# Convolution mixer, attention and two SwiGLU feed-forward blocks with Strassen-Winograd products

A Trainium2 kernel in Tile, and a series of changes to it. Each change is traced through the code, then its result is given.

The kernel runs a gated convolution block, a SwiGLU block, attention with relative bias and a second SwiGLU block over a 1024 by 1024 activation held as eight `X` tiles. Large products use seven Winograd sub-products per unit, with each operand split into a high and a low `F32R` part. `unit_order` fixes the order of the sub-products; `ensure` and `load_raw` make weight splits and load weight slabs ahead of it. TensorE accumulates in eight `bank` slots, ScalarE and VectorE make splits, sums and evacuations, and 41 `page` slots hold activations, slabs and operands. The framework derives all waits from the tile accesses, while `tc.manual_schedule()` keeps the written order of each engine.

## The inputs

The reference program's inputs, by name, type and shape:

~~~text
x: float32 [1, 1024, 1024]
mix_norm: float32 [2, 1024]
ffn_norm: float32 [2, 1024]
final_norm: float32 [1024]
conv_w_in: float32 [1, 1024, 3072]
conv_kernel: float32 [1, 3, 1024]
conv_w_out: float32 [1, 1024, 1024]
attn_w_qkv: float32 [1, 1024, 3072]
attn_w_out: float32 [1, 1024, 1024]
rel_bias: float32 [32, 16]
ffn_w_gate: float32 [2, 1024, 2816]
ffn_w_up: float32 [2, 1024, 2816]
ffn_w_down: float32 [2, 2816, 1024]
~~~

## The kernel

This version passes the check below. Parts that the changes do not touch are left out, as marked.

~~~python
import math
from itertools import chain
from contextlib import ExitStack
import numpy as np
import concourse.bass as bass
import concourse.tile as tile
from concourse import bass_isa, mybir
from concourse._compat import with_exitstack
F32 = mybir.dt.float32
F32R = mybir.dt.float32r
AF = mybir.ActivationFunctionType
ALU = mybir.AluOpType
PSUM = bass.MemoryType.PSUM
DRAM = bass.MemoryType.DRAM
S = 1024
D = 1024
DF = 2816
H = 16
KT = D // 128
FT = DF // 128
HALF = 512
NPAIR = H // 2
EPS = 1e-6
NEG = -1e30
NBUCKET = 32
MAXDIST = 2048
WINOGRAD = (1, 2, 6, 5, 7, 3, 4)
DEEP, DEEPER = (2, 4), 10
def paired(pairs, chunk, tiles):
    order = [f for c in range(0, pairs, chunk) for a in range(2) for f in range(2 * c + a, 2 * (c + chunk), 2)]
    return order + list(range(2 * pairs, tiles))
FFN_PAIRS, FFN_CHUNK = 9, 3
CONV_PAIRS, CONV_CHUNK, CO = 0, 1, 4
CONV = "conv"
PAGES = 41
SOFT = 4
FIN0 = 2
AO_WIDE = 5
AO = 5
DEEP_ORDER = (1, 2, 5, 6, 7, 3, 4)
A1, E1 = 23, 31
A2, E2 = 95, 7
N1, N2 = A1 * E1, A2 * E2
L1 = 15 * A1 + 16
L2 = 3 * A2 + 64
G0 = N1
G3 = G0 + N2
NG = G3 + 64
def t5_bucket(dist):
    exact = NBUCKET // 2
    df = np.maximum(dist, 1).astype(np.float32)
    large = exact + (np.log(df / np.float32(exact)) / np.float32(math.log(MAXDIST / exact))
                     * np.float32(NBUCKET - exact)).astype(np.int32)
    return np.where(dist < exact, dist, np.minimum(large, NBUCKET - 1))
def bucket_rows():
    oh = np.zeros((NBUCKET + 1, NG), np.float32)
    def put(col, steps, dilation, ok):
        oh[t5_bucket(np.array(steps * dilation))[()] if ok else NBUCKET, col] = 1.0
# ... lines 59 to 66 left out
    for a in range(64):
        put(G3 + 63 - a, a, 16, True)
    return oh
def view(t, off, dims):
    return bass.AP(tensor=t.tensor, offset=t.offset + off, ap=[t.ap[0]] + [list(d) for d in dims])
@with_exitstack
def trunk(ctx: ExitStack, tc: tile.TileContext, x, gains_in, cwi, ck, cwo, wqkv, wo, relb,
          wg, wu, wd, oneh, ident, out):
    nc = tc.nc
    consts = ctx.enter_context(tc.tile_pool(name="consts", bufs=1))
    pages = ctx.enter_context(tc.tile_pool(name="pages", bufs=1))
    psum = ctx.enter_context(tc.tile_pool(name="psum", bufs=8, space=PSUM))
    dram = ctx.enter_context(tc.tile_pool(name="dram", bufs=1, space=DRAM))
    ctx.enter_context(tc.manual_schedule())
    def page(name, dt=F32):
        return pages.tile([128, 1024], dt, name=name, tag="page", bufs=PAGES)
    scope = {}
    def half_page(name, dt=F32):
        return scope["pool"].tile([128, 512], dt, name=name, tag="half", bufs=scope["halves"])
    def bank():
        return psum.tile([128, 512], F32, name="bank", tag="bank")
    def half(h):
        return slice(h * HALF, (h + 1) * HALF)
    gains = consts.tile([128, 5, KT], F32)
    less = consts.tile([128, 5, KT], F32)
    taps = consts.tile([128, KT, 3], F32)
    ones = consts.tile([128, 128], F32)
    eye = consts.tile([128, 128], F32)
    eps = consts.tile([128, 1], F32)
    scratch = consts.tile([128, 1], F32)
    zcol = consts.tile([128, 2, 1], F32)
    def split(src, dst=None, eng=nc.vector):
        w = src.shape[1]
        if dst is None:
# ... lines 101 to 112 left out
    def load_raw(upto):
        while raw_state[0] < min(upto + 1, len(raw_src)):
            i = raw_state[0]
            raw_tile[i] = page("raw")
            nc.sync.dma_start(raw_tile[i][:, :raw_src[i].shape[1]], raw_src[i])
            raw_state[0] += 1
    def get_raw(i, ahead=2):
        load_raw(i + ahead)
        return raw_tile[i]
    def ensure(upto):
        while op_state[0] < min(upto + 1, len(ops)):
            key = ops[op_state[0] + 1][0] if op_state[0] + 1 < len(ops) else None
            if key in sums_of:
                sums_of.pop(key)()
            made[op_state[0]] = ops[op_state[0]][1]()
            op_state[0] += 1
    def take(key, ahead=1):
        i = op_state[1]
        assert ops[i][0] == key, (ops[i][0], key)
        ensure(i + ahead)
        op_state[1] += 1
        return made.pop(i)
    def add_slab(key, src):
        i = len(raw_src)
        raw_src.append(src)
        ops.append((key, lambda: split(get_raw(i)[:, :src.shape[1]])))
    def add_pair(u, rows, w, eng, upto, low=()):
        t = {}
        def combo(a, b, op):
            c = half_page("combo")[:, :w]
            eng.tensor_tensor(out=c, in0=a, in1=b, op=op)
            return c
        def raw(m, n, h):
            load_raw(upto(m))
            return raw_tile[rows[n]][:, h * w:h * w + w]
        def summed(m):
            if m not in t:
                if m == 7:
                    t[7] = combo(raw(7, 0, 0), raw(7, 1, 0), ALU.subtract)
                elif m == 3:
                    t[3] = combo(raw(3, 0, 1), t[6], ALU.subtract)
                else:
                    t[5] = combo(raw(6, 1, 0), raw(6, 1, 1), ALU.add)
                    t[6] = combo(t[5], raw(6, 0, 0), ALU.subtract)
            return t[m]
        def part(m):
            if m in (1, 2, 4):
                src = raw(m, *{1: (0, 0), 2: (0, 1), 4: (1, 1)}[m])
            else:
                src = summed(m) if m == 6 else (summed(m), t.pop(m))[0]
            return split(src, None, nc.vector)
        combos[u] = summed
        sums_of.update({("m", u, m): lambda m=m: summed(m) for m in (6, 7, 3)})
        return {m: (("m", u, m), lambda m=m: part(m)) for m in WINOGRAD}
    def add_deep(unit, key, u, rows, upto):
        sums, shared = {m: {} for m in DEEP}, {}
        def block(m, v, h):
            return raw_tile[rows[v][m // 4]][:, HALF + h * 256:HALF + h * 256 + 256]
        def sums_of(j, m):
            t, x = sums[m], lambda v, h: block(m, v, h)
# ... lines 173 to 180 left out
        def source(m, i):
            return block(m, *{1: (0, 0), 2: (0, 1), 4: (1, 1)}[i]) if i in (1, 2, 4) else sums[m].pop(i)
# ... lines 183 to 186 left out
                          nc.vector)
                    for j, m in enumerate(DEEP)]
        def early(op):
            w = op()
            run(*[sums_of(j, m) for j, m in enumerate(DEEP)])
            return w
        name, op = unit[5]
        unit[5] = name, lambda: early(op)
        unit.update({DEEPER + i: (("deep", (key, u), i), lambda i=i: part(i)) for i in WINOGRAD})
    def unit_order(nu, conv):
        order = [(0, 1), (1, 1), (0, 2), (1, 2), (2, 1), (2, 2), (3, 1)]
        if conv:
            order += [(0, 6), (1, 6), (3, 2)] + [(u, m) for m in (7, 5, 4, 3) for u in (0, 1)]
            order += [(2, 6), (2, 5), (2, 7)]
        else:
            order += [(3, 2)] + [(u, m) for m in (6, 7, 4, 5, 3) for u in (0, 1)] + [(2, 6), (2, 5), (2, 7)]
        order += [(3, 6), (2, 4), (2, 3), (3, 5), (3, 7), (4, 1)] + [(4, 2)] * conv + [(3, 4), (3, 3)]
        if not conv:
            for u in range(4, nu, 2):
                order += [(u, 6), (u, 5), (u, 7), (u + 1, 1), (u, 3), (u + 1, 6), (u + 1, 5), (u + 1, 7)]
                deep = [(u + 1, DEEPER + i) for i in DEEP_ORDER]
                order += deep[:4] + [(u + 1, 3), deep[4]] + [(u + 2, 1)] * (u + 2 < nu) + deep[5:]
            return order
        for u in range(4, nu - 1):
            order += [(u, 6), (u, 5), (u, 7), (u + 1, 1), (u + 1, 2), (u, 4), (u, 3)]
        u = nu - 1
        return order + [(u, m) for m in (6, 5, 7, 4, 3)]
    def add_units(key, nu, column):
        units, slabs, base = [], {}, len(raw_src)
        raw_base[key] = base
        for u in range(nu):
            rows = ((0, 1), (2, 5), (3, 6), (4, 7))[u] if u < 4 else (2 * u, 2 * u + 1)
            for n in range(2):
                slabs[rows[n]] = column(u, n)
            if u < 4 or key == CONV:
                a = ((2, 5), (3, 7), (4, 7), (4, 9))[u] if u < 4 else (2 * u + 3, 2 * u + 3)
                ahead = {m: a[m > 2] for m in WINOGRAD}
                if key != CONV and u < 2:
                    ahead = ({1: 2, 2: 3, 6: 4, 7: 5, 4: 5, 5: 5, 3: 5}, {1: 3, 2: 4, 6: 5, 7: 5, 4: 6, 5: 6, 3: 7})[u]
            elif u % 2:
                ahead = {m: 2 * u + 1 for m in WINOGRAD}
            else:
                ahead = {m: 2 * u + a for m, a in {1: 0 if u > 4 else 3, 6: 1, 5: 2, 7: 3, 3: 3}.items()}
            units.append(add_pair((key, u), [base + r for r in rows], HALF,
                                  nc.vector,
                                  lambda m, a=ahead: base + a[m],
                                  {0: (5, 4), 1: (2, 5, 4), 2: (1, 2)}.get(u, ()) if key == CONV else ()))
            if key != CONV and u > 4 and u % 2:
                add_deep(units[u], key, u, [[base + r - 2 * (1 - v) for r in rows] for v in range(2)],
                         lambda i, u=u: base + 2 * u + {1: 1, 2: 1, 3: 3, 4: 3}.get(i, 2))
        raw_src.extend(slabs[r] for r in range(2 * nu))
        ops.extend(units[u][m] for u, m in unit_order(nu, key == CONV))
    def add_down(key, w, pairs, chunk, last):
        for c in range(0, pairs, chunk):
            cols = slice(c * 256, (c + chunk) * 256)
            for n in range(0, KT, 4):
                r = len(raw_src)
                raw_src.extend(w[n + b][:, cols] for b in range(4))
                two = [add_pair((key, c, n + b), (r + b, r + b + 1), chunk * 128,
                                nc.vector,
                                lambda m, r=r: r + (3, 3, 6, 6, 4, 4, 5)[m - 1],
                                (1, 2, 6) if key == CONV and n == 0 else ()) for b in (0, 2)]
                ops.extend(t[m] for m in WINOGRAD for t in two)
        if key == CONV:
            for n in range(KT):
                add_slab(("co", 0, n), w[n][:, :CO * 128])
        for n in range(KT):
            add_slab(last + (n,), w[n][:, CO * 128 if key == CONV else pairs * 256:])
    def add_ffn(i):
        add_units(i, FT, lambda u, n: (wg, wu)[u % 2][i][u - u % 2 + n])
        add_down(i, wd[i], FFN_PAIRS, FFN_CHUNK, ("d", i))
# ... lines 258 to 284 left out
    def run(*gens):
        for _ in zip(*gens):
            pass
        for g in gens:
            for _ in g:
                pass
    HALVES = ((0, HALF), (HALF, S))
    def two_banks():
        return {c: bank() for c in HALVES}
    def both(w, ks, acts):
        banks = two_banks()
        run(product(w, ks, acts, banks))
        return banks
    X = [None] * KT
    class Norm:
        def __init__(self, gi):
            self.g = gi
            self.h = {}
            self.acc = self.rstd = None
            self.put_off = None
        def flush(self):
            if self.put_off:
                self.put_off()
            self.put_off = None
        def gain(self, k):
            return gains[:, self.g, k:k + 1]
        def square(self, k, c0=0, c1=S, eng=nc.vector):
            s = slice(c0, c1)
            if self.acc is None:
                self.acc = page("acc")
                self.rstd = page("rstd")
            acc = self.acc
            if k == 0:
                nc.scalar.activation(acc[:, s], X[k][:, s], AF.Square)
                self.flush()
                return
            sq = page("sq")
            nc.scalar.activation(sq[:, s], X[k][:, s], AF.Square)
            self.flush()
            self.put_off = lambda: eng.tensor_tensor(out=acc[:, s], in0=acc[:, s], in1=sq[:, s], op=ALU.add)
        def add(self, k):
            hi, lo = page("h_hi", F32R), page("h_lo", F32R)
            nc.scalar.activation(hi, X[k], AF.Identity, scale=self.gain(k))
            nc.vector.scalar_tensor_tensor(lo, X[k], self.gain(k), hi, op0=ALU.mult, op1=ALU.subtract)
            self.h[k] = (hi, lo)
            self.square(k)
        def chained(self, k, c0, c1):
            s = slice(c0, c1)
            if self.acc is None:
                self.acc, self.rstd = page("acc"), page("rstd")
            acc = self.acc[:, s]
            if k == 1:
                self.odd = half_page("acc2")
            to = half_page("sq") if k > 1 else self.odd if k else acc
            nc.scalar.activation(to, X[k][:, s], AF.Square)
            if 1 < k < 6:
                nc.gpsimd.dma_start(out=(acc, self.odd)[k % 2], in_=to, accum_op=ALU.add)
            add = lambda t: nc.vector.tensor_tensor(out=acc, in0=acc, in1=t, op=ALU.add)
            if k == KT - 1:
                self.flush()
                add(self.odd)
                self.odd = None
            if k > 5:
                self.put_off = lambda: add(to)
        def stats(self, c0, c1):
            self.flush()
            w = c1 - c0
            nt = w // 128
            b = bank()
            for t in range(nt):
                nc.tensor.matmul(b[:, t:t + 1], self.acc[:, c0 + 128 * t:c0 + 128 * t + 128], ones[:, 0:1],
                                 start=True, stop=True)
            r = self.r = consts.tile([128, KT], F32, name="r", tag="r", bufs=2)
            nc.scalar.activation(r[:, :nt], b[:, :nt], AF.Sqrt, scale=1.0 / D, bias=eps)
# ... lines 359 to 372 left out
    def add_to_x(n, banks):
        for (c0, c1), b in banks.items():
            nc.vector.tensor_tensor(out=X[n][:, c0:c1], in0=X[n][:, c0:c1], in1=b[:, :c1 - c0], op=ALU.add)
    tables = dram.tile([H, G3], F32, name="tables")
    def bias_tables():
        rel = consts.tile([NBUCKET + 1, H], F32, name="rel")
# ... lines 379 to 403 left out
    class Strassen:
        def __init__(self, key, norm, nu, pairs, chunk, tiles, source):
# ... lines 406 to 408 left out
            self.parts = {(q, m): dram.tile([128, HALF], F32, name=f"part_{key}_{q}_{m}")
                          for q in range(pairs) for m in range(1, 8)}
            self.plain = {f: dram.tile([128, S], F32, name=f"plain_{key}_{f}") for f in range(2 * pairs, tiles)}
# ... lines 412 to 415 left out
        def page(self, m, k):
            p = page("b", F32R)
            self.b[m][k] = p[:, :HALF], p[:, HALF:]
            return self.b[m][k]
        def hi(self, m, k, t, eng=nc.vector):
            hi, lo = self.page(m, k)
            nc.scalar.activation(hi, t, AF.Copy)
            return lambda: eng.tensor_tensor(out=lo, in0=t, in1=hi, op=ALU.subtract)
        def mm(self, u, m, b, start=False, ahead=None):
            hi, lo = take(("m", (self.key,) + u, m), ahead or self.ahead)
            n = len(self.b[m])
# ... lines 427 to 431 left out
        def save(self, b):
            t = half_page("part")
            nc.scalar.activation(t, b, AF.Copy)
            return t
        def add(self, t, b):
            nc.vector.tensor_tensor(out=t, in0=t, in1=b, op=ALU.add)
            return t
        def bank(self):
            b = bank()
            self.banks.add(b.tensor.name)
            return b
        def fresh(self, v, name):
            return half_page(name) if v.tensor.name in self.banks else v
        def first(self, u):
            d = self.st[u]
            if "q" in d:
                self.add(d["u1"], d.pop("q"))
            return d["u1"]
        def products(self, filled, hooks={}):
            for n, (u, m) in enumerate(self.order):
                d = self.st.setdefault(u, {})
                if m > DEEPER:
                    self.deeper(u, m - DEEPER)
                elif self.key != CONV and u > 3:
                    self.shallow(u, m, d)
                else:
# ... lines 458 to 461 left out
        def whole(self, u, m, d):
            if m == 1:
                d["p"] = self.bank()
            elif m in (2, 5):
                d["q" if m == 2 else "r"] = self.bank()
            self.mm((u,), m, d["q" if m == 2 else "r" if m in (5, 3) else "p"], m in (1, 2, 5))
            if m in (1, 6, 7):
                d[{1: "u1", 6: "u2", 7: "u3"}[m]] = self.save(d["p"])
            if (u, m) == (0, 6):
                self.first(0)
            if m == 4:
                self.out(u, (1, 0), d.pop("p"))
            elif m == 3:
                self.out(u, (0, 1), self.add(d.pop("u2"), d.pop("r")))
            elif m in (5, 7) and "u3" in d and "r" in d:
                self.out(u, (1, 1), self.add(d.pop("u3"), d["r"]))
            if m == 2 and u > 3 or (u, m) == (0, 4):
                for x in (u,) if u else range(4):
                    self.out(x, (0, 0), self.first(x))
                    del self.st[x]["u1"]
        def shallow(self, u, m, d):
            if m == 1:
                d["p"] = self.bank()
            elif m == 5:
                d["r"] = self.bank()
            b = d["r" if m in (5, 3) else "p"]
            self.mm((u,), m, b, m in (1, 5), 3 if u % 2 and m == 7 else None)
            if m in (1, 6, 7):
                d[{1: "u1", 6: "u2", 7: "u3"}[m]] = self.save(b)
            elif m == 3:
                self.out(u, (0, 1), self.add(d.pop("u2"), d.pop("r")))
            if m in (5, 7) and "u3" in d and "r" in d:
                t = half_page("c22")
                nc.vector.tensor_tensor(out=t, in0=d["u3"], in1=d["r"], op=ALU.add)
                self.out(u, (1, 1), t)
        def deeper(self, u, i):
            ws = take(("deep", (self.key, u), i), 3)
            n = len(self.deep[DEEP[0]][i])
            for m, (hi, lo), to in zip(DEEP, ws, ("u1", "u3")):
                d = self.st[u].setdefault(m, {})
                if i in (1, 2, 5):
                    d[{1: "p", 2: "q", 5: "r"}[i]] = bank()[:, :256]
                b = d["q" if i == 2 else "r" if i in (5, 3) else "p"]
                for k, (bhi, blo) in enumerate(self.deep[m][i]):
                    a = slice(k * 128, k * 128 + 128)
                    nc.tensor.matmul(b, hi[:, a], bhi, start=i in (1, 2, 5) and k == 0, stop=False,
                                     skip_group_check=True)
                    nc.tensor.matmul(b, hi[:, a], blo, start=False, stop=False, skip_group_check=True)
                    nc.tensor.matmul(b, lo[:, a], bhi, start=False, stop=k == n - 1, skip_group_check=True)
                t = self.st[u - 1 + (i in (5, 7, 4))][to]
                self.add(t[:, 256:] if i in (6, 5, 7, 3) else t[:, :256], b)
            if i == WINOGRAD[-1]:
# ... lines 514 to 521 left out
            def whole(h, c):
                t = half_page("deep")
                for k in range(2):
                    pool(t[:, k * 256:k * 256 + 256], *quarter(2 * h + k, c), ALU.add)
                return t
# ... lines 527 to 574 left out
            def make(m, a, b, op):
                t[m] = half_page("sum")
                nc.vector.tensor_tensor(out=t[m], in0=a, in1=b, op=op)
# ... lines 578 to 587 left out
        def load_x(self, *ns):
            for n in ns:
                X[n] = page("x")
                nc.sync.dma_start(X[n], self.source[n])
# ... lines 592 to 617 left out
            def add(n, h, b):
                nc.vector.tensor_tensor(out=X[n][:, half(h)], in0=X[n][:, half(h)], in1=b, op=ALU.add)
# ... lines 620 to 632 left out
        def idle(self, n):
            pass
        def rest(self, m):
            pass
        def at(self, u, m):
            return self.base + self.order.index((u, m))
        def run(self, start, hooks={}):
            self.base = op_state[1]
            last = self.nu - 1
            def filled(n):
                start(n)
                if self.key != CONV:
                    self.now = n + 1
                    i = self.order.index((3, 4))
                    if n == i - 10:
                        prep.append(self.deepen(2))
                    if n == i - 1:
                        prep.append(self.deepen(4))
                    for p in prep:
                        next(p, None)
                if self.key == CONV:
                    self.below(n, last)
                else:
                    if self.order[n][0] == last and n >= self.at(last, DEEPER + 6) - self.base:
                        next(feed, None)
                    if self.order[n] == (last, DEEPER + 7):
                        self.load_x(0, 2)
                        ensure(self.at(last, DEEPER + 4) + 4)
                self.idle(n)
            prep = []
            if self.key == CONV:
                self.products(filled, hooks)
                self.first_tiles()
                return
            feed = self.feed(0)
            self.products(filled, hooks)
            for c in range(0, self.pairs, self.chunk):
                self.down(c, 0, feed)
                feed = self.feed(c + self.chunk) if c + self.chunk < self.pairs else self.feed_last()
                self.down(c, 4, feed)
            run(feed)
    class Conv(Strassen):
        def __init__(self, norm):
            super().__init__(CONV, norm, 3 * KT // 2, CONV_PAIRS, CONV_CHUNK, KT, x)
            self.c, self.g, self.y, self.waiting = {}, {}, {}, []
            self.ready = False
            self.low = self.halved(range(CO))
        def operand(self, m, k, n, t):
            hi, lo = self.page(m, k)
            nc.scalar.activation(hi, t, AF.Identity, scale=self.norm.gain(n))
            nc.vector.scalar_tensor_tensor(lo, t, self.norm.gain(n), hi, op0=ALU.mult, op1=ALU.subtract)
        def squares(self, ns, h):
            for n in ns:
                self.norm.square(n, h * HALF, h * HALF + HALF, eng=nc.vector)
        def operands(self):
            gain, stt = self.norm.gain, nc.vector.scalar_tensor_tensor
            a, b = half(0), half(1)
            for k in range(4):
                self.operand(1, k, k, X[k][:, a])
            yield
            for k in range(4):
                self.operand(2, k, 4 + k, X[4 + k][:, a])
            yield
            t3, t2 = [half_page("t3") for k in range(4)], [half_page("t2") for k in range(4)]
            for k in range(4):
                nc.scalar.activation(t3[k], X[k][:, b], AF.Identity, scale=gain(k))
            for m in (6, 7, 3):
                combos[CONV, 0](m)
            lo = None
            for k in range(4):
                stt(t3[k], X[4 + k][:, b], gain(4 + k), t3[k], op0=ALU.mult, op1=ALU.subtract)
                stt(t2[k], X[k][:, a], gain(k), t3[k], op0=ALU.mult, op1=ALU.add)
                nxt = self.hi(6, k, t2[k])
                if lo:
                    lo()
                lo = nxt
                if k == 1:
                    yield
            lo()
            yield
            los = [self.hi(7, k, t3[k]) for k in range(4)]
            for lo in los:
                lo()
            yield
            for k in range(4):
                eng = nc.vector
                eng.tensor_tensor(out=X[k][:, b], in0=X[k][:, b], in1=X[k][:, a], op=ALU.subtract)
            yield
            for k in range(4):
                self.operand(5, k, k, X[k][:, b])
            for k in range(4):
                stt(t2[k], X[4 + k][:, a], gain(4 + k), t2[k], op0=ALU.mult, op1=ALU.subtract)
            yield
            los = [self.hi(4, k, t2[k]) for k in range(4)]
            for lo in los:
                lo()
            yield
            for k in range(4):
                self.operand(3, k, 4 + k, X[4 + k][:, b])
            X[:4] = [None] * 4
        def pad(self, t, h):
            p = scope["pool"].tile([128, 64], F32, name="pad", tag="pad", bufs=4)
# ... lines 735 to 737 left out
            return p
        def conv(self, t, j, h):
            g, p, y = self.g[t, h], self.pad(t, h), half_page("y")
            if h:
# ... lines 742 to 773 left out
        def step(self, upto):
            while self.waiting and (upto is None or upto > 0):
                cost = next(self.waiting[0], None)
                if cost is None:
                    self.waiting.pop(0)
# ... lines 779 to 782 left out
        def idle(self, n):
            if self.ready:
                self.step(2)
# ... lines 786 to 795 left out
        def below(self, n, last):
            if self.order[n][0] == last and n >= self.at(last, 2) - self.base:
                ensure(self.base + n + 2)
                next(self.low, None)
            if self.order[n] == (last, 7):
                self.load_x(0, 1)
                ensure(self.at(last, 3) + 2)
        def first_tiles(self):
            run(self.low)
            upper = self.halved(range(CO, KT))
            for n in range(KT):
# ... lines 807 to 812 left out
                if n >= 3:
                    next(upper, None)
            run(upper)
            for f in range(CO):
                del self.plain[f]
        def out(self, u, c, v):
            self.waiting.append(self.work(u, c, v))
        def mix(self, group1):
            norm = self.norm
            prep = self.operands()
            stats = norm.stats(0, S)
            late = [(k, h) for h in range(2) for k in range(4, KT)]
            def start(n):
                if n == 0:
                    next(prep)
                    ensure(self.at(2, 2))
                elif n == 1:
                    next(prep)
                elif n == 2:
                    ensure(self.at(3, 1))
                    next(prep)
                elif n == 3:
                    ensure(self.at(0, 6))
                    combos[CONV, 1](6)
                    combos[CONV, 1](7)
                    next(prep)
                    ensure(self.at(1, 6))
                    self.squares(range(4), 1)
                elif n == 4:
                    ensure(self.at(0, 7))
                    next(prep)
                elif n == 7:
                    ensure(self.at(1, 7))
                    next(prep)
                    ensure(self.at(1, 5))
                elif n == 8:
                    next(prep)
                    ensure(self.at(1, 4))
                elif n == 11:
                    self.first(1)
                    next(prep, None)
                    ensure(self.at(1, 3))
                elif n == 18:
                    self.ahead = 3
                for _ in range({7: 1, 9: 2, 11: 2, 12: 3}.get(n, 0)):
                    k, h = late.pop(0)
                    self.squares((k,), h)
                    if h:
                        X[k] = None
            def gather():
                for u in range(1, 4):
                    if "q" in self.st[u]:
                        self.first(u)
                next(stats)
            def spread():
                run(stats)
                nc.scalar.activation(norm.acc, norm.rstd, AF.Square)
                self.ready = True
            self.base = op_state[1]
            ensure(self.at(0, 1))
            next(prep)
            ensure(self.at(0, 2))
            self.squares(range(4), 0)
            self.run(start, {(2, 6): gather, (2, 7): spread})
            group1("co", self.plain, self.hid)
    class Swiglu(Strassen):
        def __init__(self, i, norm):
            super().__init__(i, norm, FT, FFN_PAIRS, FFN_CHUNK, FT, spill)
            self.f, self.xg, self.xd, self.gate = {}, {}, {}, {}
        def scaled(self, n, h, t, x=None):
            rstd = self.norm.rstd[:, half(h)]
            if x is None:
                nc.vector.scalar_tensor_tensor(t, X[n][:, half(h)], self.norm.gain(n), rstd, op0=ALU.mult, op1=ALU.mult)
            else:
                nc.vector.tensor_tensor(out=t, in0=x, in1=rstd, op=ALU.mult)
            return t
        def first_half(self):
# ... lines 890 to 899 left out
        def gained(self, n):
            t = X[n][:, half(0)]
            scale = (self.norm.gain(n), less[:, self.norm.g, n:n + 1])[n < 4]
            nc.scalar.activation(t, X[n][:, half(1)], AF.Identity, scale=scale)
            self.xg[n] = t
            if n > 3:
                self.xd[n - 4] = self.xg[n - 4]
                nc.gpsimd.dma_start(out=self.xd[n - 4], in_=t, accum_op=ALU.add)
        def second_half(self):
            tt = lambda out, a, b, op: nc.vector.tensor_tensor(out=out, in0=a, in1=b, op=op)
# ... lines 910 to 947 left out
        def out(self, u, c, v):
            if u % 2 == 0:
                g = self.gate[u, c] = self.fresh(v, "gate")
                nc.scalar.activation(g, v, AF.Silu)
                return
            g = self.gate.pop((u - 1, c))
            nc.vector.tensor_tensor(out=g, in0=v, in1=g, op=ALU.mult)
            run(self.store(u // 2, c, g))
        def feed_forward(self, stats, last_step, after, final=None):
# ... lines 957 to 981 left out
            for n in range(KT):
                add_to_x(n, both(take(key + (n,)), self.plain, self.hid))
                after(n)
    def by_columns(key, ks, acts, pieces, each, between, wide=4, ahead=1, added=lambda i, n: None):
        w = {}
        for i, piece in enumerate(pieces):
# ... lines 988 to 1002 left out
    spill = [dram.tile([128, 1024], F32, name=f"spill{n}") for n in range(KT)]
# ... lines 1004 to 1007 left out
        def step(k):
            next(pre[0], None)
            sw.gained(k)
        def group1(key, ks, acts):
            def added(j, n):
                if j == 0 and n > 3:
                    if n + 2 < KT:
                        ensure(op_state[1] + 1)
                    ensure(first_op + n - 4)
                elif j and n < 2:
                    ensure(first_op + n + 4)
            def between(j, n):
                nc.scalar.dma_start(spill[n][:, half(j)], X[n][:, half(j)])
                if j == 0:
                    if n == 3:
                        load_raw(raw_base[i] + 3)
                        if not i:
                            nc.scalar.activation(less, gains, AF.Copy, scale=-1.0)
                        if last_part:
                            last_part.pop()()
                    elif n == KT - 1:
                        norm.flush()
                        if i:
                            nc.scalar.activation(scratch, eps, AF.Sqrt)
                elif n == 0:
                    pre.append(norm.stats(0, HALF))
                    next(pre[0])
                    for m in (6, 7):
                        combos[i, 0](m)
                else:
                    if n == 1:
                        run(pre.pop())
                        pre.append(sw.first_half())
                    for k in ((0,), (1,), (2, 3), (4,), (5,), (6,), (7,))[n - 1]:
                        step(k)
            by_columns((key, 1), ks, acts, HALVES, lambda n, c: norm.chained(n, *c), between,
                       AO_WIDE if key == "ao" else 4, added=added)
        def last_step():
            run(pre[0])
            norm.flush()
        return sw, group1, norm.stats(HALF, S), last_step
    def load_bias(h):
        t = scope["pool"].tile([128, L1 + L2], F32, name="bias", tag="bias", bufs=2)
# ... lines 1051 to 1055 left out
    odram = [dram.tile([128, 1024], F32, name=f"odram{n}") for n in range(NPAIR)]
    vdram = [dram.tile([S, 256], F32, name=f"vdram{g}") for g in range(NPAIR // 2)]
    zdram = [[dram.tile([2, S], F32, name=f"{x}dram{n}") for x in "zr"] for n in range(NPAIR)]
    def blk(j):
        return (j // 4) * HALF + (j % 4) * 8
    def attention(norm):
        KS, KC, QS, wv = {}, {}, {}, []
        qlo = [scope["pool"].tile([128, S], F32R, name=f"ql{a}") for a in range(2)]
        for a in range(2):
            nc.gpsimd.memset(qlo[a][64 - 64 * a:128 - 64 * a].bitcast(F32), 0.0)
        vx = scope["pool"].tile([128, 16, 192], F32, name="vx", tag="vx", bufs=1)
# ... lines 1067 to 1069 left out
        parts = {}
        def qkv(p, first=False):
            parts[p] = {}
            held = []
# ... lines 1074 to 1130 left out
        def split_kq(p):
# ... lines 1132 to 1138 left out
            for h in range(2):
# ... lines 1140 to 1154 left out
                yield
        def scores(p, a, st):
            ks, kc, qs = KS[p][a], KC[p][a], QS[p][a]
            q2 = qlo[a]
# ... lines 1159 to 1163 left out
            def mm(o, k, qoff, qdims):
                nc.tensor.matmul(o, k, view(qs, qoff, qdims), start=True, stop=False)
                nc.tensor.matmul(o, k, view(q2, qoff, qdims), start=False, stop=True)
# ... lines 1167 to 1215 left out
            yield
        def softmax(st):
            lf, lh, ld, lp, mb = (st[n] for n in ("lf", "lh", "ld", "lp", "mb"))
            for dst, m in ((lf, mb), (lh, mb[:, HALF:]), (ld, mb),
# ... lines 1220 to 1223 left out
                yield
        def values(p, a, st):
            lf, lh, ld, lp = (st[n] for n in ("lf", "lh", "ld", "lp"))
            acc = [bank(), bank()]
            kd = [[128, 4], [1, 32]]
            b1 = [[32, 16], [1, 8]]
            def mm(ih, off, dims, u, rhs, first=False, last=False):
                nc.tensor.matmul(view(acc[ih], off, dims), vx[:, u, 64 * a:64 * a + 128], rhs,
                                 start=first, stop=last)
# ... lines 1233 to 1255 left out
        def finish(p):
            o, z = OZ.pop(p)
            if p < NPAIR - 1:
# ... lines 1259 to 1261 left out
                zc = scope["pool"].tile([128, 16], F32, name="zc", tag="zc", bufs=2)
# ... lines 1263 to 1275 left out
            zc = scope["pool"].tile([128, 8], F32, name="zl", tag="zl", bufs=1)
            nc.gpsimd.dma_start(zc, thin(zd))
            acts[p] = page("o_hi", F32R), page("o_lo", F32R)
            def scaled(c0, c1):
                q = slice(c0, c1)
                nc.vector.tensor_tensor(out=o[:, q], in0=o[:, q], in1=z[:, q], op=ALU.mult)
            def parts(h):
                split(o[:, half(h)], [t[:, half(h)] for t in acts[p]])
# ... lines 1284 to 1289 left out
            def rest():
                scaled(HALF, S)
                parts(1)
# ... lines 1293 to 1298 left out
        def attended():
            while put_off:
                p, o, z = put_off.pop()
                nc.vector.tensor_tensor(out=o, in0=o, in1=z, op=ALU.mult)
                nc.gpsimd.dma_start(odram[p], o)
        put_off = []
        OZ, acts = {}, {}
        def slot(n, dense, ndense, late=0, hook=iter(())):
            def other(k):
                for _ in range(k):
                    next(dense, None)
# ... lines 1310 to 1362 left out
        def load_attended(ps):
            raw = {p: page("oin") for p in ps}
            for p in ps:
                nc.sync.dma_start(raw[p], odram[p])
            return raw
        def split_attended(raw):
            return {p: split(t) for p, t in raw.items()}
# ... lines 1370 to 1397 left out
                def halves():
                    for q, t in done.items():
                        first[q] = split(t)
                        yield
# ... lines 1402 to 1408 left out
        acts.update(split_attended(load_attended(range(AO, 7))))
        ensure(ahead_ao)
        slot(H, dense, 20)
        run(dense)
        return acts
    nc.scalar.dma_start(gains, gains_in)
    def load_first():
        for n in range(KT):
            X[n] = page("x")
        for i in range(5):
            raw_tile[i] = page("raw")
        raw_state[0] = 5
        half_of = lambda t, src, h: nc.sync.dma_start(t[:, half(h)], src[:, half(h)])
        raw = lambda i, h: half_of(raw_tile[i], raw_src[i], h)
        raw(0, 0)
        for n in range(4):
            half_of(X[n], x[n], 0)
        raw(2, 0)
        raw(0, 1)
        for n in range(4, KT):
            half_of(X[n], x[n], 0)
        raw(2, 1)
        raw(3, 0)
        raw(3, 1)
        for k in range(4):
            half_of(X[k], x[k], 1)
            half_of(X[4 + k], x[4 + k], 1)
        nc.sync.dma_start(raw_tile[4], raw_src[4])
        nc.sync.dma_start(raw_tile[1], raw_src[1])
    load_first()
    nc.gpsimd.dma_start(taps, ck)
    nc.gpsimd.dma_start(eye, ident)
    nc.vector.memset(ones, 1.0)
    nc.vector.memset(eps, EPS)
    nc.vector.memset(zcol, 0.0)
    last_part = []
    with tc.tile_pool(name="first", bufs=1) as scope["pool"]:
        scope["halves"] = 20
        conv = Conv(Norm(0))
        sw, group1, *rest = into_ffn(0, Norm(2))
        conv.mix(group1)
        norm = Norm(1)
        tab = bias_tables()
        def after(n):
            norm.add(n)
            if n in (0, 2):
                next(tab, None)
        sw.feed_forward(*rest, after)
    with tc.tile_pool(name="second", bufs=1) as scope["pool"]:
        scope["halves"] = 8
        acts = attention(norm)
    with tc.tile_pool(name="third", bufs=1) as scope["pool"]:
# ... lines 1461 to 1464 left out
        def final(key, ks, hid):
            pieces = ((0, HALF), (HALF, 768), (768, S))
            sums, scale = [], []
            def each(n, c):
                s = slice(*c)
                if norm.acc is None:
                    norm.acc, norm.rstd = page("acc"), page("rstd")
                if n == 0:
                    nc.scalar.activation(norm.acc[:, s], X[n][:, s], AF.Square)
                else:
                    sq = page("sq")
# ... lines 1476 to 1478 left out
            def add_squares(keep=0):
                while len(sums) > keep:
                    sq, s = sums.pop(0)
                    nc.vector.tensor_tensor(out=norm.acc[:, s], in0=norm.acc[:, s], in1=sq[:, s], op=ALU.add)
            def scaled(i, n, rstd):
                s = slice(*pieces[i])
                nc.vector.tensor_tensor(out=X[n][:, s], in0=X[n][:, s], in1=rstd, op=ALU.mult)
                (nc.sync, nc.scalar)[n % 2].dma_start(out[n][:, s], X[n][:, s])
            def some(k):
                for _ in range(min(k, len(scale))):
                    scaled(*scale.pop(0))
            def squared_sum(i, extra=None):
# ... lines 1491 to 1498 left out
                r = consts.tile([128, KT], F32, name="r", tag="r", bufs=2)
# ... lines 1500 to 1506 left out
            def spread(diag):
                b = bank()
                w = diag.shape[1]
                nc.tensor.matmul(b[:, :w], ones, diag, start=True, stop=True)
                return b[:, :w]
# ... lines 1512 to 1523 left out
            def tile_done(i, n):
                if i < len(pieces) - 1 or n < KT - 1:
                    between(i, n)
# ... lines 1527 to 1535 left out
def layouts(i):
    def tiles(w):
        k, n = w.shape
        return w.reshape(k // 128, 128, n // 128, 128).transpose(2, 1, 0, 3).reshape(n // 128, 128, k)
    def rows(w, pairs, chunk):
        k = w.shape[0] // 128
        return tiles(w).reshape(-1, 128, k, 128)[:, :, paired(pairs, chunk, k)].reshape(-1, 128, w.shape[0])
    def cols(v):
        return v.reshape(-1, KT, 128).transpose(2, 0, 1)
# ... lines 1545 to 1560 left out
def kernel(**inputs):
# ... lines 1562 to 1565 left out
    for name, a in layouts({k: np.asarray(v) for k, v in inputs.items()}).items():
        arrays[f"in_{name}"] = np.ascontiguousarray(a)
        aps[name] = nc.dram_tensor(f"in_{name}", a.shape, mybir.dt.from_np(a.dtype), kind="ExternalInput").ap()
    out = nc.dram_tensor("out_0", (KT, 128, S), F32, kind="ExternalOutput").ap()
# ... lines 1570 to 1577 left out
~~~

## The check

Each version is built for the chip and then run in the instruction-level simulator with its race detector on. The run must end, and the outputs must be finite and agree with the reference within bounds. A version can fail by a data race (a PSUM bank conflict among them), a semaphore race, a deadlock, NaN or inf, wrong values, a read of memory that it has not written, or a refusal by the build. The simulator fills memory that was never written with NaN and refuses most reads of bytes that still belong to an earlier tile. Tile gives a tile its slot at its first write; tiles of one tag take their slots in the order in which the code first writes them, while other ready work may be reordered; a deadlock over slots is found when the kernel is built.

## Change 1, to the kernel above

~~~diff
--- before.py
+++ after.py
@@ -221,6 +221,9 @@
             if u < 4 or key == CONV:
                 a = ((2, 5), (3, 7), (4, 7), (4, 9))[u] if u < 4 else (2 * u + 3, 2 * u + 3)
                 ahead = {m: a[m > 2] for m in WINOGRAD}
+                if key == CONV and u < 5:
+                    a = ((2, 6), (3, 7), (4, 8), (5, 9), (5, 11))[u]
+                    ahead = {m: a[m > 2] for m in WINOGRAD}
                 if key != CONV and u < 2:
                     ahead = ({1: 2, 2: 3, 6: 4, 7: 5, 4: 5, 5: 5, 3: 5}, {1: 3, 2: 4, 6: 5, 7: 5, 4: 6, 5: 6, 3: 7})[u]
             elif u % 2:
@@ -328,6 +331,21 @@
             nc.vector.scalar_tensor_tensor(lo, X[k], self.gain(k), hi, op0=ALU.mult, op1=ALU.subtract)
             self.h[k] = (hi, lo)
             self.square(k)
+        def summed(self, k, h):
+            s = half(h)
+            if self.acc is None:
+                self.acc, self.rstd, self.odd, self.sq = page("acc"), page("rstd"), page("acc2"), None
+            to = (self.acc, self.odd)[k % 2][:, s]
+            if k < 2:
+                nc.scalar.activation(to, X[k][:, s], AF.Square)
+                return
+            self.sq = page("sq") if k % 2 == 0 else self.sq
+            sq = self.sq[:, half(k % 2)]
+            nc.scalar.activation(sq, X[k][:, s], AF.Square)
+            nc.gpsimd.dma_start(out=to, in_=sq, accum_op=ALU.add)
+        def joined(self):
+            nc.vector.tensor_tensor(out=self.acc, in0=self.acc, in1=self.odd, op=ALU.add)
+            self.odd = self.sq = None
         def chained(self, k, c0, c1):
             s = slice(c0, c1)
             if self.acc is None:
~~~

For the convolution's first five units it sets new bounds on how far `load_raw` runs ahead, and it adds two `Norm` methods, `summed` and `joined`, that nothing yet calls. Two things are to be checked: whether every `raw_tile` entry that unit 4's products 1 and 2 read is loaded by then, and whether the `page` slots still come free in the order in which the code first writes them.

Unit 4 of the convolution owns slabs 8 and 9, and its new pair `(5, 11)` lets products 1 and 2 ask only for `load_raw(base + 5)`. `ensure` makes operations strictly in `unit_order`, where (3, 6) has index 21 and (4, 1) and (4, 2) have 26 and 27. The sum for (3, 6) calls `load_raw` up to 9, so slab 8 is loaded before unit 4 reads it. Units 0 to 3 ask for 6, 7, 8 and 9 in their sums, and their highest rows are 1, 5, 6 and 7.

`summed` and `joined` have no caller, so only slab order moves: 6 joins 5 in the third `prep` step, 8 comes with unit 2's sum, 10 and 11 come later. The tightest point is `ensure(self.at(1, 3))` at `n == 11`. Live are `X[4]` to `X[7]`, 28 operand pages, slabs 3, 4, 6, 7 and 8, `acc`, one pending `sq` and the split weights of (0, 3) and (1, 3): 4 + 28 + 5 + 1 + 1 + 2 = 41. `rstd` is unwritten and holds no slot. The next `sq` takes the pending one's slot, whose add needs nothing newer.

Verdict: it passes the check.

Result: the version passed the check.

## Change 2, to the kernel above

~~~diff
--- before.py
+++ after.py
@@ -872,7 +872,6 @@
             ensure(self.at(0, 1))
             next(prep)
             ensure(self.at(0, 2))
-            self.squares(range(4), 0)
             self.run(start, {(2, 6): gather, (2, 7): spread})
             group1("co", self.plain, self.hid)
     class Swiglu(Strassen):
@@ -1433,8 +1432,9 @@
         for k in range(4):
             half_of(X[k], x[k], 1)
             half_of(X[4 + k], x[4 + k], 1)
-        nc.sync.dma_start(raw_tile[4], raw_src[4])
-        nc.sync.dma_start(raw_tile[1], raw_src[1])
+        for i in (4, 1):
+            nc.sync.dma_start(raw_tile[i], raw_src[i])
+    nc.vector.memset(ones, 1.0)
     load_first()
     nc.gpsimd.dma_start(taps, ck)
     nc.gpsimd.dma_start(eye, ident)
~~~

It removes the call `self.squares(range(4), 0)` from `mix`, adds an earlier memset of `ones` before `load_first`, and writes two raw loads as a loop. Two things are to be checked: whether the two memsets of `ones` are ordered before every matmul that reads it, and whether the first half of `norm.acc` is written before it is added to and covers all eight `X` tiles.

Both memsets of `ones` run on VectorE and both write 1.0 over the whole tile. The convolution's `norm.stats(0, S)` first reads `ones` when `gather` runs at (2, 6), long after both, and the access history orders that matmul behind them. The raw loads keep their order, slab 4 and then slab 1. That place holds.

`Norm.square` writes `acc` directly only for `k == 0`; every other `k` adds into it. The removed call was the one that ran `square(0, 0, 512)`. What remains is `self.squares(range(4), 1)` at `n == 3`, which takes a `page` slot for `acc` and writes columns 512 to 1023 only.

`late` starts with (4, 0). At `n == 7` its square is made and its add is put off. At `n == 9` the square of (5, 0) calls `flush`, and that add reads `acc[:, 0:512]`. Nothing has written those columns: they are what an earlier tile left in the reused slot, so the read is refused. On a chip stale bytes would enter the sum. The first-half squares of `X[0]` to `X[3]` are missing as well, but the read is met first.

Verdict: it reads memory that it has not written, or goes out of bounds.

Result: the version read memory that it had not written, or went out of bounds.

~~~text
RuntimeError: Attempt to read data for sbuf tensor acc_406 (id: 72) accessed memory that's potentially conflicting with
  - w_235 (line 82, id: 27)
~~~

## Change 3, on top of change 1

~~~diff
--- before.py
+++ after.py
@@ -32,7 +32,7 @@
 FFN_PAIRS, FFN_CHUNK = 9, 3
 CONV_PAIRS, CONV_CHUNK, CO = 0, 1, 4
 CONV = "conv"
-PAGES = 41
+PAGES = 36
 SOFT = 4
 FIN0 = 2
 AO_WIDE = 5
@@ -196,11 +196,11 @@
     def unit_order(nu, conv):
         order = [(0, 1), (1, 1), (0, 2), (1, 2), (2, 1), (2, 2), (3, 1)]
         if conv:
-            order += [(0, 6), (1, 6), (3, 2)] + [(u, m) for m in (7, 5, 4, 3) for u in (0, 1)]
+            order += [(3, 2), (4, 1), (4, 2)] + [(u, m) for m in (6, 7, 5, 4, 3) for u in (0, 1)]
             order += [(2, 6), (2, 5), (2, 7)]
         else:
             order += [(3, 2)] + [(u, m) for m in (6, 7, 4, 5, 3) for u in (0, 1)] + [(2, 6), (2, 5), (2, 7)]
-        order += [(3, 6), (2, 4), (2, 3), (3, 5), (3, 7), (4, 1)] + [(4, 2)] * conv + [(3, 4), (3, 3)]
+        order += [(3, 6), (2, 4), (2, 3), (3, 5), (3, 7)] + [(4, 1)] * (not conv) + [(3, 4), (3, 3)]
         if not conv:
             for u in range(4, nu, 2):
                 order += [(u, 6), (u, 5), (u, 7), (u + 1, 1), (u, 3), (u + 1, 6), (u + 1, 5), (u + 1, 7)]
@@ -216,13 +216,15 @@
         raw_base[key] = base
         for u in range(nu):
             rows = ((0, 1), (2, 5), (3, 6), (4, 7))[u] if u < 4 else (2 * u, 2 * u + 1)
+            if key == CONV and u < 5:
+                rows = ((0, 1), (2, 6), (3, 7), (4, 8), (5, 9))[u]
             for n in range(2):
                 slabs[rows[n]] = column(u, n)
             if u < 4 or key == CONV:
                 a = ((2, 5), (3, 7), (4, 7), (4, 9))[u] if u < 4 else (2 * u + 3, 2 * u + 3)
                 ahead = {m: a[m > 2] for m in WINOGRAD}
                 if key == CONV and u < 5:
-                    a = ((2, 6), (3, 7), (4, 8), (5, 9), (5, 11))[u]
+                    a = ((2, 6), (3, 8), (4, 9), (5, 9), (5, 11))[u]
                     ahead = {m: a[m > 2] for m in WINOGRAD}
                 if key != CONV and u < 2:
                     ahead = ({1: 2, 2: 3, 6: 4, 7: 5, 4: 5, 5: 5, 3: 5}, {1: 3, 2: 4, 6: 5, 7: 5, 4: 6, 5: 6, 3: 7})[u]
@@ -493,8 +495,8 @@
                 self.out(u, (0, 1), self.add(d.pop("u2"), d.pop("r")))
             elif m in (5, 7) and "u3" in d and "r" in d:
                 self.out(u, (1, 1), self.add(d.pop("u3"), d["r"]))
-            if m == 2 and u > 3 or (u, m) == (0, 4):
-                for x in (u,) if u else range(4):
+            if m == 2 and u > 4 or (u, m) in ((0, 4), (3, 7)):
+                for x in {0: range(4), 3: (4,) * (self.key == CONV)}.get(u, (u,)):
                     self.out(x, (0, 0), self.first(x))
                     del self.st[x]["u1"]
         def shallow(self, u, m, d):
@@ -701,7 +703,7 @@
             nc.vector.scalar_tensor_tensor(lo, t, self.norm.gain(n), hi, op0=ALU.mult, op1=ALU.subtract)
         def squares(self, ns, h):
             for n in ns:
-                self.norm.square(n, h * HALF, h * HALF + HALF, eng=nc.vector)
+                self.norm.summed(n, h)
         def operands(self):
             gain, stt = self.norm.gain, nc.vector.scalar_tensor_tensor
             a, b = half(0), half(1)
@@ -714,8 +716,6 @@
             t3, t2 = [half_page("t3") for k in range(4)], [half_page("t2") for k in range(4)]
             for k in range(4):
                 nc.scalar.activation(t3[k], X[k][:, b], AF.Identity, scale=gain(k))
-            for m in (6, 7, 3):
-                combos[CONV, 0](m)
             lo = None
             for k in range(4):
                 stt(t3[k], X[4 + k][:, b], gain(4 + k), t3[k], op0=ALU.mult, op1=ALU.subtract)
@@ -844,43 +844,48 @@
                 if n == 0:
                     next(prep)
                     ensure(self.at(2, 2))
+                    self.squares(range(4), 0)
                 elif n == 1:
                     next(prep)
                 elif n == 2:
-                    ensure(self.at(3, 1))
+                    self.first(0)
                     next(prep)
                 elif n == 3:
+                    self.first(1)
+                    ensure(self.at(3, 2))
+                    combos[CONV, 0](6)
+                    ensure(self.at(4, 2))
+                elif n == 4:
                     ensure(self.at(0, 6))
                     combos[CONV, 1](6)
-                    combos[CONV, 1](7)
-                    next(prep)
                     ensure(self.at(1, 6))
                     self.squares(range(4), 1)
-                elif n == 4:
-                    ensure(self.at(0, 7))
+                elif n == 5:
+                    next(prep)
                     next(prep)
                 elif n == 7:
                     ensure(self.at(1, 7))
+                    self.first(2)
+                elif n == 8:
                     next(prep)
                     ensure(self.at(1, 5))
-                elif n == 8:
+                elif n == 9:
+                    self.first(3)
+                    self.first(4)
                     next(prep)
                     ensure(self.at(1, 4))
                 elif n == 11:
-                    self.first(1)
                     next(prep, None)
                     ensure(self.at(1, 3))
                 elif n == 18:
                     self.ahead = 3
-                for _ in range({7: 1, 9: 2, 11: 2, 12: 3}.get(n, 0)):
+                if n > 9 and late:
                     k, h = late.pop(0)
                     self.squares((k,), h)
                     if h:
                         X[k] = None
             def gather():
-                for u in range(1, 4):
-                    if "q" in self.st[u]:
-                        self.first(u)
+                norm.joined()
                 next(stats)
             def spread():
                 run(stats)
@@ -890,7 +895,6 @@
             ensure(self.at(0, 1))
             next(prep)
             ensure(self.at(0, 2))
-            self.squares(range(4), 0)
             self.run(start, {(2, 6): gather, (2, 7): spread})
             group1("co", self.plain, self.hid)
     class Swiglu(Strassen):
@@ -1451,12 +1455,15 @@
         for k in range(4):
             half_of(X[k], x[k], 1)
             half_of(X[4 + k], x[4 + k], 1)
-        nc.sync.dma_start(raw_tile[4], raw_src[4])
-        nc.sync.dma_start(raw_tile[1], raw_src[1])
+        for i in (4, 1):
+            nc.sync.dma_start(raw_tile[i], raw_src[i])
+    nc.vector.memset(ones, 1.0)
     load_first()
     nc.gpsimd.dma_start(taps, ck)
     nc.gpsimd.dma_start(eye, ident)
-    nc.vector.memset(ones, 1.0)
+    warm = bank()
+    for _ in range(10):
+        nc.tensor.matmul(warm[:, :128], ones, ones, start=True, stop=True)
     nc.vector.memset(eps, EPS)
     nc.vector.memset(zcol, 0.0)
     last_part = []
~~~

It moves unit 4's first two products forward, retimes `start`, sums squares through `summed` and `joined`, adds warm-up matmuls and cuts `PAGES` to 36. Two things are to be checked: whether each `first` call frees a `q` bank before the eight `bank` slots run out, and whether 36 `page` slots cover all operands, raw slabs and sums live together, in first-write order.

Units 0 to 3 take `p` and `q` banks in products 0 to 7. `first(0)` at `n == 2` and `first(1)` at `n == 3` free two `q` banks, so (4, 1) and (4, 2) bring the count back to eight: five `p`, then `q` of units 2, 3 and 4. Products 10 and 11, (0, 6) and (1, 6), reuse `p`. Banks suffice up to there.

`start(7)` calls `ensure(self.at(1, 7))`, which splits (0, 7) and then (1, 7). With TensorE past (1, 6), the pages held are `X[0]` to `X[7]` (8), operands of products 1, 2, 6 and 7 (16), slabs 0 to 8 (9), `acc` and `odd` (2) and the weight page of (0, 7): 36 of 36.

The weight page of (1, 7) needs a 37th, so its activation stops ScalarE, whose queue the Trainium skill's PSUM page calls strict FIFO. Behind it stands the `save` of `p` after (0, 6). (0, 7) writes that same bank and must wait for the `save`, so the weight page of (0, 7) is never released. The low part of the (1, 7) split stops VectorE, and the other 35 pages have readers later on these stalled engines. The circle is closed.

Verdict: it deadlocks.

Result: the version deadlocked.

~~~text
DeadlockException: Deadlock detected!
Tile w_507 (needed by I-508, InstActivation from kernel.py::107) is waiting for a slot of tag 'page' of pool 'pages' (bufs=36); all of that tag's slots are held by acc2_304, acc_302, b_248, b_251, b_254, b_257, b_281, b_284, b_287, b_290, b_341, b_345, b_364, b_369, b_458, b_460, b_462, b_464, raw_123, raw_124, raw_125, raw_126, raw_127, raw_387, raw_395, raw_422, raw_424, w_504, x_115, x_116, x_117, x_118, x_119, x_120, x_121, x_122.
If the tiles on a line above must be live at the same time, raise bufs= for their tag or give some of them another tag.
  line 1595, in kernel: with tile.TileContext(nc) as tc:
~~~

## Change 4, on top of change 1

~~~diff
--- before.py
+++ after.py
@@ -196,11 +196,11 @@
     def unit_order(nu, conv):
         order = [(0, 1), (1, 1), (0, 2), (1, 2), (2, 1), (2, 2), (3, 1)]
         if conv:
-            order += [(0, 6), (1, 6), (3, 2)] + [(u, m) for m in (7, 5, 4, 3) for u in (0, 1)]
+            order += [(3, 2), (4, 1), (4, 2)] + [(u, m) for m in (6, 7, 5, 4, 3) for u in (0, 1)]
             order += [(2, 6), (2, 5), (2, 7)]
         else:
             order += [(3, 2)] + [(u, m) for m in (6, 7, 4, 5, 3) for u in (0, 1)] + [(2, 6), (2, 5), (2, 7)]
-        order += [(3, 6), (2, 4), (2, 3), (3, 5), (3, 7), (4, 1)] + [(4, 2)] * conv + [(3, 4), (3, 3)]
+        order += [(3, 6), (2, 4), (2, 3), (3, 5), (3, 7)] + [(4, 1)] * (not conv) + [(3, 4), (3, 3)]
         if not conv:
             for u in range(4, nu, 2):
                 order += [(u, 6), (u, 5), (u, 7), (u + 1, 1), (u, 3), (u + 1, 6), (u + 1, 5), (u + 1, 7)]
@@ -216,6 +216,8 @@
         raw_base[key] = base
         for u in range(nu):
             rows = ((0, 1), (2, 5), (3, 6), (4, 7))[u] if u < 4 else (2 * u, 2 * u + 1)
+            if key == CONV and u < 5:
+                rows = ((0, 1), (2, 6), (3, 7), (4, 8), (5, 9))[u]
             for n in range(2):
                 slabs[rows[n]] = column(u, n)
             if u < 4 or key == CONV:
@@ -493,8 +495,8 @@
                 self.out(u, (0, 1), self.add(d.pop("u2"), d.pop("r")))
             elif m in (5, 7) and "u3" in d and "r" in d:
                 self.out(u, (1, 1), self.add(d.pop("u3"), d["r"]))
-            if m == 2 and u > 3 or (u, m) == (0, 4):
-                for x in (u,) if u else range(4):
+            if m == 2 and u > 4 or (u, m) in ((0, 4), (3, 7)):
+                for x in {0: range(4), 3: (4,) * (self.key == CONV)}.get(u, (u,)):
                     self.out(x, (0, 0), self.first(x))
                     del self.st[x]["u1"]
         def shallow(self, u, m, d):
@@ -701,7 +703,7 @@
             nc.vector.scalar_tensor_tensor(lo, t, self.norm.gain(n), hi, op0=ALU.mult, op1=ALU.subtract)
         def squares(self, ns, h):
             for n in ns:
-                self.norm.square(n, h * HALF, h * HALF + HALF, eng=nc.vector)
+                self.norm.summed(n, h)
         def operands(self):
             gain, stt = self.norm.gain, nc.vector.scalar_tensor_tensor
             a, b = half(0), half(1)
@@ -714,8 +716,6 @@
             t3, t2 = [half_page("t3") for k in range(4)], [half_page("t2") for k in range(4)]
             for k in range(4):
                 nc.scalar.activation(t3[k], X[k][:, b], AF.Identity, scale=gain(k))
-            for m in (6, 7, 3):
-                combos[CONV, 0](m)
             lo = None
             for k in range(4):
                 stt(t3[k], X[4 + k][:, b], gain(4 + k), t3[k], op0=ALU.mult, op1=ALU.subtract)
@@ -872,15 +872,13 @@
                     ensure(self.at(1, 3))
                 elif n == 18:
                     self.ahead = 3
-                for _ in range({7: 1, 9: 2, 11: 2, 12: 3}.get(n, 0)):
+                if n > 9 and late:
                     k, h = late.pop(0)
                     self.squares((k,), h)
                     if h:
                         X[k] = None
             def gather():
-                for u in range(1, 4):
-                    if "q" in self.st[u]:
-                        self.first(u)
+                norm.joined()
                 next(stats)
             def spread():
                 run(stats)
@@ -890,7 +888,6 @@
             ensure(self.at(0, 1))
             next(prep)
             ensure(self.at(0, 2))
-            self.squares(range(4), 0)
             self.run(start, {(2, 6): gather, (2, 7): spread})
             group1("co", self.plain, self.hid)
     class Swiglu(Strassen):
@@ -1451,12 +1448,15 @@
         for k in range(4):
             half_of(X[k], x[k], 1)
             half_of(X[4 + k], x[4 + k], 1)
-        nc.sync.dma_start(raw_tile[4], raw_src[4])
-        nc.sync.dma_start(raw_tile[1], raw_src[1])
+        for i in (4, 1):
+            nc.sync.dma_start(raw_tile[i], raw_src[i])
+    nc.vector.memset(ones, 1.0)
     load_first()
     nc.gpsimd.dma_start(taps, ck)
     nc.gpsimd.dma_start(eye, ident)
-    nc.vector.memset(ones, 1.0)
+    warm = bank()
+    for _ in range(10):
+        nc.tensor.matmul(warm[:, :128], ones, ones, start=True, stop=True)
     nc.vector.memset(eps, EPS)
     nc.vector.memset(zcol, 0.0)
     last_part = []
~~~

It moves unit 4's first two products forward, reorders the raw slabs, switches `squares` to `summed` and `joined`, and adds warm-up matmuls, leaving most of `start` unchanged. Two things are to be checked: whether both halves of `norm.acc` and `odd` receive the squares of `X[0]` to `X[3]` before anything accumulates there, and whether eight `bank` slots suffice for `p` and `q` of units 0 to 4.

`summed` writes `acc` or `odd` directly only for `k < 2`. The remaining early call, `self.squares(range(4), 1)` at `n == 3`, fills only their second halves, and the removed call was the one with `h` equal to 0. `summed(4, 0)` would therefore accumulate into unwritten bytes. That needs a run; a slot deadlock is found at build and is met first.

Products 0 to 7 take `p` and `q` of units 0 to 3, eight banks. (4, 1), product 8, asks for a ninth `bank`. The earliest release is `self.first(0)`, written after (0, 6), product 10.

Its add is on VectorE, and VectorE is stopped too. `start(7)` runs `ensure(self.at(1, 5))`, index 15. Pages held are `X[4]` to `X[7]` (4), operands of products 1, 2, 6, 7 and 5 (20), slabs 0 to 7 (8), `acc` and `odd` (2) and weights of indices 8 to 14 (7): 41. The weight page of index 15 finds no slot, its high part stops ScalarE, and its low part stops VectorE ahead of the add. The seven weights wait for (4, 1), (4, 1) for a bank, the bank for that add.

Verdict: it deadlocks.

Result: the version deadlocked.

~~~text
DeadlockException: Deadlock detected!
Tile bank_521 (needed by I-522, InstMatmult from kernel.py::449) is waiting for a slot of tag 'bank' (without tag= or offset=, a tile's tag is its name) of pool 'psum' (bufs=8); all of that tag's slots are held by bank_266, bank_302, bank_338, bank_367, bank_433, bank_455, bank_468, bank_483.
Tile w_518 (needed by I-519, InstActivation from kernel.py::107) is waiting for a slot of tag 'page' of pool 'pages' (bufs=41); all of that tag's slots are held by acc2_425, acc_423, b_248, b_251, b_254, b_257, b_281, b_284, b_287, b_290, b_331, b_335, b_358, b_363, b_406, b_408, b_410, b_412, b_499, b_502, b_505, b_508, raw_123, raw_124, raw_125, raw_126, raw_127, raw_351, raw_386, raw_395, w_383, w_392, w_401, w_420, w_448, w_496, w_515, x_119, x_120, x_121, x_122.
[cut]
~~~

## Change 5, on top of change 1

This one passes the check and is taken as given; later changes start from it.

~~~diff
--- before.py
+++ after.py
@@ -196,11 +196,11 @@
     def unit_order(nu, conv):
         order = [(0, 1), (1, 1), (0, 2), (1, 2), (2, 1), (2, 2), (3, 1)]
         if conv:
-            order += [(0, 6), (1, 6), (3, 2)] + [(u, m) for m in (7, 5, 4, 3) for u in (0, 1)]
+            order += [(3, 2), (4, 1), (4, 2)] + [(u, m) for m in (6, 7, 5, 4, 3) for u in (0, 1)]
             order += [(2, 6), (2, 5), (2, 7)]
         else:
             order += [(3, 2)] + [(u, m) for m in (6, 7, 4, 5, 3) for u in (0, 1)] + [(2, 6), (2, 5), (2, 7)]
-        order += [(3, 6), (2, 4), (2, 3), (3, 5), (3, 7), (4, 1)] + [(4, 2)] * conv + [(3, 4), (3, 3)]
+        order += [(3, 6), (2, 4), (2, 3), (3, 5), (3, 7)] + [(4, 1)] * (not conv) + [(3, 4), (3, 3)]
         if not conv:
             for u in range(4, nu, 2):
                 order += [(u, 6), (u, 5), (u, 7), (u + 1, 1), (u, 3), (u + 1, 6), (u + 1, 5), (u + 1, 7)]
@@ -216,13 +216,15 @@
         raw_base[key] = base
         for u in range(nu):
             rows = ((0, 1), (2, 5), (3, 6), (4, 7))[u] if u < 4 else (2 * u, 2 * u + 1)
+            if key == CONV and u < 5:
+                rows = ((0, 1), (2, 6), (3, 7), (4, 8), (5, 9))[u]
             for n in range(2):
                 slabs[rows[n]] = column(u, n)
             if u < 4 or key == CONV:
                 a = ((2, 5), (3, 7), (4, 7), (4, 9))[u] if u < 4 else (2 * u + 3, 2 * u + 3)
                 ahead = {m: a[m > 2] for m in WINOGRAD}
                 if key == CONV and u < 5:
-                    a = ((2, 6), (3, 7), (4, 8), (5, 9), (5, 11))[u]
+                    a = ((2, 6), (3, 8), (4, 9), (5, 9), (5, 11))[u]
                     ahead = {m: a[m > 2] for m in WINOGRAD}
                 if key != CONV and u < 2:
                     ahead = ({1: 2, 2: 3, 6: 4, 7: 5, 4: 5, 5: 5, 3: 5}, {1: 3, 2: 4, 6: 5, 7: 5, 4: 6, 5: 6, 3: 7})[u]
@@ -493,8 +495,8 @@
                 self.out(u, (0, 1), self.add(d.pop("u2"), d.pop("r")))
             elif m in (5, 7) and "u3" in d and "r" in d:
                 self.out(u, (1, 1), self.add(d.pop("u3"), d["r"]))
-            if m == 2 and u > 3 or (u, m) == (0, 4):
-                for x in (u,) if u else range(4):
+            if m == 2 and u > 4 or (u, m) in ((0, 4), (3, 7)):
+                for x in {0: range(4), 3: (4,) * (self.key == CONV)}.get(u, (u,)):
                     self.out(x, (0, 0), self.first(x))
                     del self.st[x]["u1"]
         def shallow(self, u, m, d):
@@ -701,7 +703,7 @@
             nc.vector.scalar_tensor_tensor(lo, t, self.norm.gain(n), hi, op0=ALU.mult, op1=ALU.subtract)
         def squares(self, ns, h):
             for n in ns:
-                self.norm.square(n, h * HALF, h * HALF + HALF, eng=nc.vector)
+                self.norm.summed(n, h)
         def operands(self):
             gain, stt = self.norm.gain, nc.vector.scalar_tensor_tensor
             a, b = half(0), half(1)
@@ -714,8 +716,6 @@
             t3, t2 = [half_page("t3") for k in range(4)], [half_page("t2") for k in range(4)]
             for k in range(4):
                 nc.scalar.activation(t3[k], X[k][:, b], AF.Identity, scale=gain(k))
-            for m in (6, 7, 3):
-                combos[CONV, 0](m)
             lo = None
             for k in range(4):
                 stt(t3[k], X[4 + k][:, b], gain(4 + k), t3[k], op0=ALU.mult, op1=ALU.subtract)
@@ -844,43 +844,49 @@
                 if n == 0:
                     next(prep)
                     ensure(self.at(2, 2))
+                    self.squares(range(4), 0)
                 elif n == 1:
                     next(prep)
                 elif n == 2:
-                    ensure(self.at(3, 1))
+                    self.first(0)
                     next(prep)
                 elif n == 3:
+                    self.first(1)
+                    ensure(self.at(3, 2))
+                    combos[CONV, 0](6)
+                    ensure(self.at(4, 2))
+                elif n == 4:
                     ensure(self.at(0, 6))
                     combos[CONV, 1](6)
-                    combos[CONV, 1](7)
-                    next(prep)
                     ensure(self.at(1, 6))
                     self.squares(range(4), 1)
-                elif n == 4:
-                    ensure(self.at(0, 7))
+                elif n == 7:
                     next(prep)
-                elif n == 7:
+                elif n == 8:
                     ensure(self.at(1, 7))
+                    self.first(2)
+                elif n == 9:
+                    self.first(3)
+                    next(prep)
+                    self.first(4)
+                elif n == 10:
                     next(prep)
                     ensure(self.at(1, 5))
-                elif n == 8:
+                elif n == 12:
                     next(prep)
                     ensure(self.at(1, 4))
-                elif n == 11:
-                    self.first(1)
+                elif n == 14:
                     next(prep, None)
                     ensure(self.at(1, 3))
                 elif n == 18:
                     self.ahead = 3
-                for _ in range({7: 1, 9: 2, 11: 2, 12: 3}.get(n, 0)):
+                if n > 9 and late:
                     k, h = late.pop(0)
                     self.squares((k,), h)
                     if h:
                         X[k] = None
             def gather():
-                for u in range(1, 4):
-                    if "q" in self.st[u]:
-                        self.first(u)
+                norm.joined()
                 next(stats)
             def spread():
                 run(stats)
@@ -890,7 +896,6 @@
             ensure(self.at(0, 1))
             next(prep)
             ensure(self.at(0, 2))
-            self.squares(range(4), 0)
             self.run(start, {(2, 6): gather, (2, 7): spread})
             group1("co", self.plain, self.hid)
     class Swiglu(Strassen):
@@ -1451,12 +1456,15 @@
         for k in range(4):
             half_of(X[k], x[k], 1)
             half_of(X[4 + k], x[4 + k], 1)
-        nc.sync.dma_start(raw_tile[4], raw_src[4])
-        nc.sync.dma_start(raw_tile[1], raw_src[1])
+        for i in (4, 1):
+            nc.sync.dma_start(raw_tile[i], raw_src[i])
+    nc.vector.memset(ones, 1.0)
     load_first()
     nc.gpsimd.dma_start(taps, ck)
     nc.gpsimd.dma_start(eye, ident)
-    nc.vector.memset(ones, 1.0)
+    warm = bank()
+    for _ in range(10):
+        nc.tensor.matmul(warm[:, :128], ones, ones, start=True, stop=True)
     nc.vector.memset(eps, EPS)
     nc.vector.memset(zcol, 0.0)
     last_part = []
~~~

## Change 6, on top of change 5

~~~diff
--- before.py
+++ after.py
@@ -224,7 +224,7 @@
                 a = ((2, 5), (3, 7), (4, 7), (4, 9))[u] if u < 4 else (2 * u + 3, 2 * u + 3)
                 ahead = {m: a[m > 2] for m in WINOGRAD}
                 if key == CONV and u < 5:
-                    a = ((2, 6), (3, 8), (4, 9), (5, 9), (5, 11))[u]
+                    a = ((2, 6), (3, 7), (4, 8), (5, 9), (5, 11))[u]
                     ahead = {m: a[m > 2] for m in WINOGRAD}
                 if key != CONV and u < 2:
                     ahead = ({1: 2, 2: 3, 6: 4, 7: 5, 4: 5, 5: 5, 3: 5}, {1: 3, 2: 4, 6: 5, 7: 5, 4: 6, 5: 6, 3: 7})[u]
@@ -1456,15 +1456,12 @@
         for k in range(4):
             half_of(X[k], x[k], 1)
             half_of(X[4 + k], x[4 + k], 1)
-        for i in (4, 1):
-            nc.sync.dma_start(raw_tile[i], raw_src[i])
-    nc.vector.memset(ones, 1.0)
+        nc.sync.dma_start(raw_tile[4], raw_src[4])
+        nc.sync.dma_start(raw_tile[1], raw_src[1])
     load_first()
     nc.gpsimd.dma_start(taps, ck)
     nc.gpsimd.dma_start(eye, ident)
-    warm = bank()
-    for _ in range(10):
-        nc.tensor.matmul(warm[:, :128], ones, ones, start=True, stop=True)
+    nc.vector.memset(ones, 1.0)
     nc.vector.memset(eps, EPS)
     nc.vector.memset(zcol, 0.0)
     last_part = []
~~~

It lowers the raw look-ahead of convolution units 1 and 2 by one slab for products after 2, removes the warm-up matmuls and puts the memset of `ones` back after `load_first`. Two things are to be checked: whether `load_raw` has loaded every slab that the sums of units 1 and 2 read, and whether the later raw loads keep a `page` first-write order in which slots come free.

The convolution's rows are (0, 1), (2, 6), (3, 7), (4, 8) and (5, 9) for units 0 to 4. Unit 1's sums now call `load_raw(base + 7)` and read slabs 2 and 6; unit 2's call `load_raw(base + 8)` and read 3 and 7. Unit 3 still asks for 9 and reads 4 and 8. `raw` loads up to its bound before it returns a slab, so each read has its load in front of it. The single memset of `ones` precedes the `stats` matmuls, the first of them at (2, 6).

Slabs 8 and 9 are now first written later, each one unit on. At `n == 10` the pages are 8 `X`, 16 operands, slabs 0 to 7, `acc`, `odd`, the weight of (1, 7) and four new operands: 39 of 41. Slab 8 comes with the sum for (2, 6), inside `ensure(self.at(1, 3))` at `n == 14`. Slabs 0, 1, 2 and 6 have had their last readers by then, so four `X`, 28 operands, slabs 3, 4, 5, 7 and 8, `acc`, `odd` and two weights make 41. (0, 3) needs only reads already written, so its weight page frees a slot for the next `sq`.

Verdict: it passes the check.

Result: the version passed the check.
